# A change to a kernel

A Trainium2 kernel in Tile. Each change is traced through the code before it is run; then its result is given, and at the end why.

## The inputs

From the reference program:

~~~python
D_MODEL = 1024
BATCH = 1
SEQ = 512
DEPTH = 1
ML_HEADS = 4
ML_HEAD_DIM = 128
ML_WIDTH = ML_HEADS * ML_HEAD_DIM
ML_CHUNK = 64
CONV_WIDTH = 4
AT_HEADS = 8
AT_HEAD_DIM = 64
AT_WIDTH = AT_HEADS * AT_HEAD_DIM
MIX_WIDTH = ML_WIDTH + AT_WIDTH
MOBA_BLOCK = 256
MOBA_TOPK = 3
MOBA_QCHUNK = 64
EPS = 1e-6
PROJ_SIZES = (2 * ML_WIDTH, ML_WIDTH, ML_WIDTH, ML_WIDTH, ML_HEADS, ML_HEADS, AT_WIDTH, AT_WIDTH, AT_WIDTH, AT_WIDTH)
PROJ_WIDTH = 4 * ML_WIDTH + ML_WIDTH + 2 * ML_HEADS + 4 * AT_WIDTH
kernel_name = 'hybrid_mlstm_moba_alibi'
_drawn_inputs = setup_inputs
def setup_inputs(seed: int = 0) -> dict:
    key = jax.random.key(seed)
    ks = jax.random.split(key, 12)
    f32 = jnp.float32
    x = jax.random.normal(ks[0], (BATCH, SEQ, D_MODEL), f32)
    norm_w = 1.0 + 0.05 * jax.random.normal(ks[1], (DEPTH, D_MODEL), f32)
    w_in = jax.random.normal(ks[2], (DEPTH, D_MODEL, PROJ_WIDTH), f32) * D_MODEL ** -0.5
    b_igate = 0.1 * jax.random.normal(ks[3], (DEPTH, ML_HEADS), f32)
    b_fgate = jnp.linspace(3.0, 6.0, ML_HEADS, dtype=f32)[None, :] + 0.1 * jax.random.normal(ks[4], (DEPTH, ML_HEADS), f32)
    conv_w = jax.random.normal(ks[5], (DEPTH, CONV_WIDTH, 2 * ML_WIDTH), f32) * CONV_WIDTH ** -0.5
    conv_b = 0.02 * jax.random.normal(ks[6], (DEPTH, 2 * ML_WIDTH), f32)
    mlstm_norm_w = 1.0 + 0.05 * jax.random.normal(ks[7], (DEPTH, ML_WIDTH), f32)
    q_norm_w = 1.0 + 0.05 * jax.random.normal(ks[8], (DEPTH, AT_HEAD_DIM), f32)
    k_norm_w = 1.0 + 0.05 * jax.random.normal(ks[9], (DEPTH, AT_HEAD_DIM), f32)
    w_out = jax.random.normal(ks[10], (DEPTH, MIX_WIDTH, D_MODEL), f32) * MIX_WIDTH ** -0.5
    return {'x': x, 'norm_w': norm_w, 'w_in': w_in, 'b_igate': b_igate, 'b_fgate': b_fgate,
            'conv_w': conv_w, 'conv_b': conv_b, 'mlstm_norm_w': mlstm_norm_w,
            'q_norm_w': q_norm_w, 'k_norm_w': k_norm_w, 'w_out': w_out}
def setup_inputs(seed=0):
    import zlib
    import numpy as np
    out = dict(_drawn_inputs(seed))
    spreads = {}
    factors = {'b_igate': 200.0, 'conv_b': 7.187, 'mlstm_norm_w': 3.007, 'q_norm_w': 8.0, 'k_norm_w': 8.0}
    for name, (base, spread) in spreads.items():
        noise = np.random.default_rng([zlib.crc32(name.encode()), seed]).standard_normal(out[name].shape)
        drawn = base * np.exp(spread * noise) if base else spread * noise
        out[name] = __import__('jax').numpy.asarray(drawn.astype(out[name].dtype))
    for name, factor in factors.items():
        out[name] = (out[name] * factor).astype(out[name].dtype)
    return out
~~~

## The kernel

This version passes the check below.

~~~python
from contextlib import ExitStack
import numpy as np
import concourse.bass as bass
import concourse.tile as tile
from concourse import mybir
from concourse._compat import with_exitstack
from concourse.masks import make_identity
F32 = mybir.dt.float32
F32R = mybir.dt.float32r
AF = mybir.ActivationFunctionType
ALU = mybir.AluOpType
AX = mybir.AxisListType
P = 128
D = 1024
S = 512
NT = S // P
KT = D // P
MLH = 4
ATH = 8
EPS = 1e-6
BIG = 1e30
C_NW, C_CW, C_CB, C_MN, C_QW, C_KW, C_GB = 0, 8, 40, 48, 52, 53, 54
NSMALL = 62
def _chunks():
    r = np.arange
    qk = []
    for h in range(MLH):
        qk.append((r(h * 128, h * 128 + 128), r(512 + h * 128, 512 + h * 128 + 128)))
    return [
        ("zA", np.concatenate([r(2560, 2568), r(2048, 2304)])),
        ("aq", r(2568, 3080)),
        ("ak", r(3080, 3592)),
        ("zB", r(2304, 2560)),
        ("av", r(3592, 4104)),
        ("qk0", np.concatenate([*qk[0], *qk[1]])),
        ("qk1", np.concatenate([*qk[2], *qk[3]])),
        ("mo", r(1536, 2048)),
        ("mv", r(1024, 1536)),
        ("az", r(4104, 4616)),
    ]
SLACK = 150.0
class Engine:
    def __init__(self, plan, eng, rate, fixed):
        self.plan, self.eng, self.rate, self.fixed = plan, eng, rate, fixed
        self.clock, self.table = 0.0, 2
    def __getattr__(self, name):
        fn = getattr(self.eng, name)
        def issue(out, *args, **kw):
            n = 1
            for d in out.shape[1:]:
                n *= d
            cost = n / self.rate + self.fixed
            if name == "activation":
                group = {AF.Exp: 1, AF.Silu: 2, AF.Sigmoid: 3}.get(args[1], self.table)
                if group != self.table:
                    cost += 1300.0
                    self.table = group
            self.clock = max(self.clock, self.plan.now) + cost
            fn(out, *args, **kw)
            return self.clock + SLACK
        return issue
class Plan:
    def __init__(self):
        self.now, self.programs, self.count = 0.0, [], 0
    def add(self, program, rank=5, ready=0.0):
        self.count += 1
        self.programs.append([rank, self.count, program, (ready, None, False)])
        self.programs.sort(key=lambda p: p[:2])
    def run(self, pe_steps=2):
        for p in list(self.programs):
            while True:
                t, cond, pe = p[3]
                if self.now < t or (cond and not cond()) or (pe and pe_steps <= 0):
                    break
                try:
                    r = next(p[2])
                except StopIteration:
                    self.programs.remove(p)
                    break
                pe_steps -= pe
                p[3] = r if isinstance(r, tuple) else (r, None, False)
    def until(self, cond):
        n = 0
        while not cond():
            self.now += 100.0
            self.run()
            n += 1
            assert n < 10000
class Bufs:
    def __init__(self, plan, tiles):
        self.plan, self.free = plan, [[0.0, t] for t in tiles]
    def ok(self, n=1):
        return sum(f <= self.plan.now for f, _ in self.free) >= n
    def get(self):
        self.free.sort(key=lambda f: f[0])
        return self.free.pop(0)[1]
    def put(self, when, *tiles):
        self.free.extend([when, t] for t in tiles)
@with_exitstack
def hybrid_layer(ctx: ExitStack, tc: tile.TileContext, xT, x, w_in, w_out, smalls, out):
    nc = tc.nc
    const = ctx.enter_context(tc.tile_pool(name="const", bufs=1))
    wp = ctx.enter_context(tc.tile_pool(name="wp", bufs=1))
    small = ctx.enter_context(tc.tile_pool(name="small", bufs=2))
    psum = ctx.enter_context(tc.tile_pool(name="psum", bufs=1, space=bass.MemoryType.PSUM))
    ctx.enter_context(tc.manual_schedule())
    plan = Plan()
    act = Engine(plan, nc.scalar, 1.2, 220.0)
    dve = Engine(plan, nc.vector, 0.96, 80.0)
    pool = Engine(plan, nc.gpsimd, 0.3, 100.0)
    def sb(name, shape, dtype=F32):
        return const.tile(shape, dtype, name=name)
    b5 = Bufs(plan, [sb(f"b5_{i}", [P, 1280]) for i in range(6)])
    b2 = Bufs(plan, [sb(f"b2_{i}", [P, S]) for i in range(3)])
    br = Bufs(plan, [sb(f"br_{i}", [P, S], F32R) for i in range(8)])
    banks = Bufs(plan, [psum.tile([P, S], F32, name=f"bank{i}") for i in range(8)])
    KEEP = 3
    def bank_ok():
        return banks.ok(KEEP)
    def pe(t=0.0, cond=None):
        return (t, cond, True)
    def pe_bank(t=0.0):
        return (t, bank_ok, True)
    def when(cond, t=0.0):
        return (t, cond, False)
    def mm(out_, lhsT, rhs, start=True, stop=True):
        n = 1
        for d in rhs.shape[1:]:
            n *= d
        plan.now += n / 2.4 if rhs.dtype == F32R else 4 * max(n, 128) / 2.4
        nc.tensor.matmul(out_, lhsT=lhsT, rhs=rhs, start=start, stop=stop, skip_group_check=True)
    def transpose(out_, in_, idn):
        plan.now += 107.0
        nc.tensor.transpose(out_, in_, idn)
    sm = sb("sm", [P, NSMALL])
    nc.sync.dma_start(sm, smalls)
    pieces = []
    off = 0
    for name, cols in _chunks():
        n = len(cols)
        for kk in range(4):
            pieces.append((name, kk, n, w_in, off))
            off += P * 2 * n
    off = 0
    for half in range(2):
        for kk in range(4):
            pieces.append((f"wo{half}", kk, 512, w_out, off))
            off += P * 2 * 512
    xh = sb("xh", [P, KT, S], F32R)
    xl = sb("xl", [P, KT, S], F32R)
    W = {}
    raws = {}
    nload, nsplit = [0], [0]
    def src_ap(i):
        _, _, n, src, o = pieces[i]
        return bass.AP(tensor=src.tensor, offset=src.offset + o, ap=[[2 * n, P], [1, 2 * n]])
    def pair(t, n):
        return t[:, :2 * n].rearrange("p (k n) -> p k n", k=2)
    def load_w(dst=None):
        i = nload[0]
        if i >= len(pieces) or (dst is None and i - max(nsplit[0], 4) >= 3):
            return
        nload[0] += 1
        if dst is None:
            dst = wp.tile([P, 1024], F32, name="raw", tag="raw", bufs=3)
        n = pieces[i][2]
        nc.sync.dma_start(dst[:, :2 * n], src_ap(i))
        raws[i] = pair(dst, n)
    def g_split(i):
        name, kk, n, _, _ = pieces[i]
        raw = raws.pop(i)
        hi = pair(wp.tile([P, 1024], F32R, name="whi", tag="whi", bufs=6), n)
        lo = pair(wp.tile([P, 1024], F32R, name="wlo", tag="wlo", bufs=6), n)
        t = act.copy(hi, raw)
        yield t
        dve.tensor_tensor(lo, raw, hi.bitcast(F32), op=ALU.subtract)
        W[name, kk] = (hi, lo)
        load_w()
    def split_w():
        i = nsplit[0]
        if i < len(pieces):
            nsplit[0] += 1
            plan.add(g_split(i), rank=1)
    def need_w(name, kk):
        plan.until(lambda: (name, kk) in W)
        return W[name, kk]
    ident = sb("ident", [P, P])
    make_identity(nc, ident)
    mhalf = sb("mhalf", [P, 8])
    nc.gpsimd.memset(mhalf, -0.5)
    dist = sb("dist", [P, S])
    nc.gpsimd.iota(dist, pattern=[[1, S]], base=-384, channel_multiplier=-1,
                   allow_small_or_imprecise_dtypes=True)
    nc.gpsimd.affine_select(out=dist, in_=dist, pattern=[[-1, S]], compare_op=ALU.is_ge, fill=-BIG,
                            base=384, channel_multiplier=1)
    one_col = sb("one_col", [P, 1])
    nc.gpsimd.memset(one_col, 1.0)
    sz = sb("sz", [P, NT, 512])
    tq = sb("tq", [P, NT, 512])
    tk = sb("tk", [P, NT, 512])
    vbuf = sb("vbuf", [P, NT * MLH * 129])
    tv = vbuf[:, :NT * 512].rearrange("p (t n) -> p t n", t=NT)
    mv = vbuf.rearrange("p (t h e) -> p t h e", t=NT, h=MLH)
    cv = [sb(f"cv{i}", [P, 2, 512]) for i in range(2)]
    ot = sb("ot", [P, 4, 512])
    gates = sb("gates", [P, NT, 8])
    rstd = sb("rstd", [P, NT])
    rs2 = sb("rs2", [P, NT])
    rstdb = sb("rstdb", [P, S])
    acol = sb("acol", [P, NT, 4])
    emcol = sb("emcol", [P, NT, 4])
    mrow = sb("mrow", [4, S])
    xps = Bufs(plan, [sb(f"xp{i}", [P, S + 3]) for i in range(2)])
    for _, xp in xps.free:
        nc.gpsimd.memset(xp[:, 0:3], 0.0)
    def cvt(c):
        return cv[c // 2][:, c % 2] if c < 4 else tq[:, c - 4]
    flat = lambda ap: ap.rearrange("p a n -> p (a n)")
    xraw = [flat(tq)[:, 0:1024], flat(tq)[:, 1024:2048], flat(tk)[:, 0:1024], flat(tk)[:, 1024:2048]]
    xtok = [flat(ot)[:, 0:1024], flat(ot)[:, 1024:2048], flat(cv[0]), flat(cv[1])]
    zb = [b5.get() for _ in range(2)]
    def load_x(kk, u):
        nc.sync.dma_start(xraw[kk][:, u * 512:(u + 1) * 512],
                          bass.AP(tensor=xT.tensor, offset=xT.offset + kk * P * 1024 + u * 512,
                                  ap=[[1024, P], [1, 512]]))
    load_x(0, 0)
    load_w(zb[0][:, 0:528])
    load_x(0, 1)
    for kk in range(1, 4):
        load_w(zb[kk // 2][:, (kk % 2) * 528:(kk % 2) * 528 + 528])
        for u in range(2):
            load_x(kk, u)
    for _ in range(3):
        load_w()
    for t in range(NT):
        nc.sync.dma_start(xtok[t], x[t * P:(t + 1) * P, :])
    def split_x(k):
        raw = xraw[k // 2][:, (k % 2) * 512:(k % 2 + 1) * 512]
        nw = sm[:, C_NW + k:C_NW + k + 1]
        act.activation(xh[:, k], raw, AF.Copy, scale=nw)
        dve.scalar_tensor_tensor(xl[:, k], raw, nw, xh[:, k].bitcast(F32), op0=ALU.mult, op1=ALU.subtract)
    for kk in range(4):
        split_x(2 * kk)
        for _ in g_split(kk):
            pass
        nsplit[0] += 1
        split_x(2 * kk + 1)
    b5.put(0.0, *zb)
    act.clock = dve.clock = plan.now
    def mm3(ps, lh, ll, rh, rl, first, last):
        mm(ps, lh, rh, first, False)
        mm(ps, lh, rl, False, False)
        mm(ps, ll, rh, False, last)
    def tok_mm(ps, name, t, k):
        hi, lo = need_w(name, k // 2)
        ts = slice(t * P, (t + 1) * P)
        mm3(ps, xh[:, k, ts], xl[:, k, ts], hi[:, k % 2], lo[:, k % 2], k == 0, k == KT - 1)
    def feat_mm(ps, name, f, k):
        hi, lo = need_w(name, k // 2)
        fs = slice(f * P, (f + 1) * P)
        mm3(ps, hi[:, k % 2, fs], lo[:, k % 2, fs], xh[:, k], xl[:, k], k == 0, k == KT - 1)
    def main_bank():
        plan.until(banks.ok)
        return banks.get()
    def group(g, mul, evac, n=512):
        ps = main_bank()
        for k in range(KT):
            mul(ps[:, :n], k)
            if (g, k) in ((0, 2), (1, 2), (3, 1), (3, 3)):
                split_w()
            plan.run()
        plan.add(evac(ps), rank=0, ready=plan.now + SLACK)
    have = {"q": 0, "k": 0, "v": 0, "conv": 0, "z": 0, "mv": 0, "mo": 0}
    def ev_qk(dst, t, qscale, key):
        def ev(ps):
            yield when(b2.ok)
            sq = b2.get()
            t_ = act.activation(sq, ps, AF.Square)
            yield t_
            st = small.tile([P, 8], F32, name="st", tag="st", bufs=4)
            t_ = dve.tensor_reduce(st, sq.rearrange("p (h d) -> p h d", h=8), axis=AX.X, op=ALU.add)
            t_ += 500.0
            b2.put(t_, sq)
            yield t_
            r = small.tile([P, 8], F32, name="rq", tag="rq", bufs=4)
            pool.tensor_scalar(r, st, rs2[:, t:t + 1], EPS, op0=ALU.mult, op1=ALU.add)
            pool.tensor_tensor(r, r, mhalf, op=ALU.pow)
            yield pool.tensor_scalar(r, r, rstd[:, t:t + 1], qscale, op0=ALU.mult, op1=ALU.mult)
            t_ = dve.tensor_tensor(dst[:, t].rearrange("p (h d) -> p h d", h=8),
                                   ps.rearrange("p (h d) -> p h d", h=8),
                                   r[:, :, None].to_broadcast([P, 8, 64]), op=ALU.mult)
            banks.put(t_, ps)
            yield t_
            have[key] += 1
        return ev
    def ev_scale(dst, t, key, heads=None):
        def ev(ps):
            src = ps if heads is None else ps.rearrange("p (h e) -> p h e", h=heads)
            t_ = act.activation(dst, src, AF.Copy, scale=rstd[:, t:t + 1])
            banks.put(t_, ps)
            yield t_
            have[key] += 1
        return ev
    def ev_conv(c):
        def ev(ps):
            ft = (c // 2) + 4 * (c % 2)
            yield when(xps.ok)
            xp = xps.get()
            t_ = dve.tensor_tensor(xp[:, 3:3 + S], ps, rstdb, op=ALU.mult)
            banks.put(t_, ps)
            yield t_
            y = cvt(c)
            cw = lambda k: sm[:, C_CW + ft * 4 + k:C_CW + ft * 4 + k + 1]
            yield when((lambda: have["A"] == ATH) if c >= 4 else None)
            yield act.activation(y, xp[:, 3:3 + S], AF.Identity, scale=cw(3), bias=sm[:, C_CB + ft:C_CB + ft + 1])
            for k in range(3):
                t_ = dve.scalar_tensor_tensor(y, xp[:, k:k + S], cw(k), y, op0=ALU.mult, op1=ALU.add)
            xps.put(plan.now, xp)
            yield t_
            have["conv"] += 1
        return ev
    def g_rstdb():
        yield pe_bank()
        ps = banks.get()
        for t in range(NT):
            mm(ps[:, t * P:(t + 1) * P], rstd[:, t:t + 1].to_broadcast([P, P]), ident, t == 0, t == NT - 1)
        yield plan.now + SLACK
        banks.put(dve.tensor_copy(rstdb, ps), ps)
    def g_gates():
        for t in range(NT):
            dve.scalar_tensor_tensor(gates[:, t], gates[:, t], rstd[:, t:t + 1], sm[:, C_GB:C_GB + 8],
                                     op0=ALU.mult, op1=ALU.add)
        f = gates[:, :, 4:8]
        g16 = lambda name: small.tile([P, NT, 4], F32, name=name, bufs=1)
        nab, e, z, q, w2, ls = (g16(n) for n in ("nab", "gexp", "gz", "gq", "gw", "gls"))
        yield dve.scalar_tensor_tensor(nab, f, -1.0, f, op0=ALU.mult, op1=ALU.min)
        yield act.activation(e, nab, AF.Exp)
        dve.tensor_scalar(z, e, 2.0, None, op0=ALU.add)
        dve.reciprocal(z, z)
        dve.tensor_tensor(z, z, e, op=ALU.mult)
        dve.tensor_tensor(w2, z, z, op=ALU.mult)
        dve.tensor_scalar(q, w2, 1.0 / 15, None, op0=ALU.mult)
        for c in (13, 11, 9, 7, 5, 3):
            dve.scalar_tensor_tensor(q, q, 1.0 / c, w2, op0=ALU.add, op1=ALU.mult)
        dve.scalar_tensor_tensor(q, q, 1.0, z, op0=ALU.add, op1=ALU.mult)
        dve.tensor_scalar(e, f, 0.0, None, op0=ALU.min)
        t_ = dve.scalar_tensor_tensor(ls, q, -2.0, e, op0=ALU.mult, op1=ALU.add)
        yield when(lambda: b2.ok() and b5.ok())
        fb, stb = b2.get(), b5.get()
        frow, stk = fb[0:4], stb[0:4, :1024].rearrange("p (a n) -> p a n", a=2)
        yield pe_bank(t_)
        pl = banks.get()
        for t in range(NT):
            transpose(pl[0:4, t * P:(t + 1) * P], ls[:, t, :], ident)
        yield plan.now + SLACK
        t_ = dve.tensor_tensor_scan(frow, one_col[0:4, :].to_broadcast([4, S]), pl[0:4, :], 0.0,
                                    op0=ALU.mult, op1=ALU.add)
        banks.put(t_, pl)
        yield pe_bank()
        pi = banks.get()
        for t in range(NT):
            transpose(pi[0:4, t * P:(t + 1) * P], gates[:, t, 0:4], ident)
        yield plan.now + SLACK
        banks.put(dve.tensor_tensor(stk[:, 0], pi[0:4, :], frow, op=ALU.subtract), pi)
        dve.tensor_tensor_scan(mrow, one_col[0:4, :].to_broadcast([4, S]), stk[:, 0], 0.0,
                               op0=ALU.mult, op1=ALU.max)
        t_ = dve.scalar_tensor_tensor(stk[:, 1], frow, -1.0, mrow, op0=ALU.mult, op1=ALU.subtract)
        yield pe_bank(t_)
        pc = banks.get()
        for u in range(2):
            for t in range(NT):
                transpose(pc[:, u * 16 + t * 4:u * 16 + t * 4 + 4], stk[:, u, t * P:(t + 1) * P], ident[0:4, 0:4])
        t_ = plan.now + SLACK
        b2.put(t_, fb)
        b5.put(t_, stb)
        yield t_
        dve.tensor_copy(acol, pc[:, 0:16].rearrange("p (t h) -> p t h", t=NT))
        banks.put(act.activation(emcol, pc[:, 16:32].rearrange("p (t h) -> p t h", t=NT), AF.Exp), pc)
        have["gates"] = 1
    pts = {}
    live = [0]
    have["A"] = have["exp"] = have["at"] = 0
    offs = [0, 128, 384, 768]
    def g_attn(h):
        rank = 5 + h / 100
        hs = slice(h * 64, h * 64 + 64)
        qw, kw = sm[:, C_QW:C_QW + 1], sm[:, C_KW:C_KW + 1]
        yield when(lambda: have["q"] == NT and have["k"] == NT and live[0] < 3 and br.ok(3) and b2.ok()
                   and b5.ok(2) and (h < 2 or h - 2 in pts))
        live[0] += 1
        qs, kh, kl, eh, db, pr = br.get(), br.get(), br.get(), b2.get(), b5.get(), b5.get()
        dq, dk = (db[:, u * 512:u * 512 + 512].rearrange("p (t n) -> p t n", t=NT) for u in range(2))
        tt = []
        for src, dst in ((tq, dq), (tk, dk)):
            tt.append(pool.tensor_copy(dst.rearrange("p t (u n) -> p t u n", u=2),
                                       src[:, :, hs][:, :, None, :].to_broadcast([P, NT, 2, 64])))
        te = pool.tensor_scalar(eh, dist, 2.0 ** -(h + 1), 0.0, op0=ALU.mult, op1=ALU.add)
        mn, sums, rec = (small.tile([P, NT], F32, name=n, tag=n, bufs=4) for n in ("mn", "sums", "rec"))
        done = {"qk": 0, "p": 0, "t": 0}
        at = [0.0]
        def finish(key, t):
            at[0] = max(at[0], t)
            done[key] += 1
        def g_side(src, t0, w, hi, lo, rows):
            yield pe_bank(t0)
            ps = banks.get()
            for t in range(NT):
                transpose(ps[:, t * P:(t + 1) * P], src[:, t], ident)
            yield plan.now + SLACK
            yield act.activation(hi, ps, AF.Copy, scale=w)
            t_ = dve.scalar_tensor_tensor(lo[rows], ps[rows], w[rows], hi[rows].bitcast(F32),
                                          op0=ALU.mult, op1=ALU.subtract)
            banks.put(t_, ps)
            have["A"] += 0.5
            finish("qk", t_)
        def g_tile(i):
            n = P * (i + 1)
            nn = max(n, 256)
            yield pe_bank(max(at[0], te))
            ps = banks.get()
            ts = slice(i * P, (i + 1) * P)
            mm(ps[:, :nn], qs[:, ts], kh[:, :nn], True, False)
            mm(ps[:, :nn], qs[:, ts], kl[:, :nn], False, True)
            yield plan.now + SLACK
            p_ = pr[:, offs[i]:offs[i] + n]
            t_ = dve.tensor_tensor_reduce(p_, ps[:, :n], eh[:, S - n:], scale=-1.0, scalar=BIG,
                                          op0=ALU.add, op1=ALU.min, accum_out=mn[:, i:i + 1])
            banks.put(t_, ps)
            yield t_
            yield act.activation(p_, p_, AF.Exp, scale=-1.0, bias=mn[:, i:i + 1], accum_out=sums[:, i:i + 1])
            have["exp"] += 1
            dve.reciprocal(rec[:, i:i + 1], sums[:, i:i + 1])
            finish("p", dve.tensor_scalar(p_, p_, rec[:, i:i + 1], None, op0=ALU.mult))
        def g_pt(a, blocks, pt):
            yield pe_bank(at[0])
            ps = banks.get()
            n = P * len(blocks)
            for b, (i, j) in enumerate(blocks):
                transpose(ps[:, b * P:(b + 1) * P], pr[:, offs[i] + j * P:offs[i] + (j + 1) * P], ident)
            yield plan.now + SLACK
            t_ = (act.copy, dve.tensor_copy, act.copy)[a](pt[:, 512 * a:512 * a + n], ps[:, :n])
            banks.put(t_, ps)
            finish("t", t_)
        plan.add(g_side(dq, tt[0], qw, qs, qs, slice(64, 128)), rank)
        plan.add(g_side(dk, tt[1], kw, kh, kl, slice(0, 128)), rank)
        yield when(lambda: done["qk"] == 2)
        b5.put(plan.now, db)
        for i in range(NT):
            plan.add(g_tile(i), rank)
        yield when(lambda: done["p"] == NT and b5.ok())
        b2.put(plan.now, eh)
        br.put(plan.now, qs, kh, kl)
        pt = b5.get()
        for a, blocks in enumerate(([(0, 0), (1, 0), (2, 0), (3, 0)],
                                    [(1, 1), (2, 1), (3, 1), (3, 3)],
                                    [(2, 2), (3, 2)])):
            plan.add(g_pt(a, blocks, pt), rank)
        yield when(lambda: done["t"] == 3)
        b5.put(plan.now, pr)
        live[0] -= 1
        pts[h] = (pt, [pt[:, 0:512], pt[:, 512:896], pt[:, 1024:1280], pt[:, 896:1024]], at[0])
        if h % 2 == 0:
            return
        yield when(lambda: h - 1 in pts and have["v"] == NT)
        yield pe_bank(max(pts[h][2], pts[h - 1][2]))
        acc = banks.get()
        for j in range(NT):
            for g in (h - 1, h):
                r0 = 64 * (g % 2)
                mm(acc[r0:r0 + 64, j * P:], tv[:, j, g * 64:g * 64 + 64], pts[g][1][j], j == 0, j == NT - 1)
            plan.now -= 4 * (S - j * P) / 2.4
            if j < NT - 1:
                yield pe()
        b5.put(plan.now, pts[h - 1][0], pts[h][0])
        yield plan.now + SLACK
        banks.put(dve.tensor_copy(ot[:, h // 2], acc), acc)
        have["at"] += 1
    def g_silu():
        yield when(lambda: have["conv"] == 8 and have["exp"] == ATH * NT and have["z"] == 8)
        for t in (cv[0], cv[1], tq):
            yield act.activation(t, t, AF.Silu)
            have["silu"] += 1
        for t in range(NT):
            yield act.activation(sz[:, t], sz[:, t], AF.Silu, scale=rstd[:, t:t + 1])
    def g_sig():
        yield when(lambda: have["mo"] == NT)
        yield act.activation(tk, tk, AF.Sigmoid)
        have["sig"] = 1
    have["silu"] = have["sig"] = have["gates"] = have["mlive"] = have["y"] = 0
    yh, yl = {}, {}
    def put_y(f, src, scale, t_=0.0):
        hi, lo = (br.get(), br.get()) if f < 4 else (xh[:, f - 4], xl[:, f - 4])
        if scale is None:
            yield act.copy(hi, src)
            t_ = dve.tensor_tensor(lo, src, hi.bitcast(F32), op=ALU.subtract)
        else:
            yield act.activation(hi, src, AF.Copy, scale=scale)
            t_ = dve.scalar_tensor_tensor(lo, src, scale, hi.bitcast(F32), op0=ALU.mult, op1=ALU.subtract)
        yh[f], yl[f] = hi, lo
        yield t_
    def g_mlstm(h):
        yield when(lambda: have["gates"] and have["mlive"] < 4 and b5.ok() and len(pts) == ATH)
        have["mlive"] += 1
        wt = b5.get()
        wo = [0, 512, 896, 1152]
        Wt = [wt[:, wo[j]:wo[j] + S - j * P] for j in range(NT)]
        yield pe_bank()
        ps = banks.get()
        mm(ps, ident[0:4, h:h + 1].to_broadcast([4, P]), mrow)
        yield plan.now + SLACK
        for j in range(NT):
            t_ = act.activation(Wt[j], ps[:, j * P:], AF.Exp, scale=-1.0, bias=acol[:, j, h:h + 1])
        banks.put(t_, ps)
        yield t_
        for j in range(NT):
            dg = Wt[j][:, 0:P]
            tw = pool.affine_select(out=dg, in_=dg, pattern=[[1, P]], compare_op=ALU.is_ge, fill=0.0,
                                    base=0, channel_multiplier=-1)
        yield when(lambda: have["silu"] > min(h, 2))
        qT, kT = cvt(2 * h), cvt(2 * h + 1)
        for j in range(NT):
            yield pe_bank()
            ps = banks.get()
            n = S - j * P
            mm(ps[:, :n], kT[:, j * P:(j + 1) * P], qT[:, j * P:])
            yield max(tw, plan.now + SLACK)
            tw = dve.scalar_tensor_tensor(Wt[j], ps[:, :n], 128.0 ** -0.5, Wt[j], op0=ALU.mult, op1=ALU.mult)
            banks.put(tw, ps)
        yield when(lambda: have["mv"] == NT and have["sig"] and b2.ok(), tw)
        gb = b2.get()
        g = gb.rearrange("p (t e) -> p t e", t=NT)
        for pr_ in range(2):
            yield pe_bank()
            acc = banks.get()
            av = acc[:, 0:258].rearrange("p (a e) -> p a e", a=2)
            first = True
            for u in range(2):
                i = 2 * pr_ + u
                if u:
                    yield pe()
                for j in range(i + 1):
                    mm(av[:, u], Wt[j][:, (i - j) * P:(i - j + 1) * P], mv[:, j, h, :], first, u == 1 and j == i)
                    first = False
            yield plan.now + SLACK
            den = small.tile([P, 2], F32, name="den", tag="den", bufs=4)
            dve.tensor_copy(den, av[:, :, 128])
            dve.scalar_tensor_tensor(den, den, -1.0, den, op0=ALU.mult, op1=ALU.max)
            dve.tensor_tensor(den, den, emcol[:, 2 * pr_:2 * pr_ + 2, h], op=ALU.max)
            dve.reciprocal(den, den)
            for u in range(2):
                i = 2 * pr_ + u
                t_ = dve.scalar_tensor_tensor(g[:, i], av[:, u, 0:128], den[:, u:u + 1],
                                              tk[:, i, h * P:(h + 1) * P], op0=ALU.mult, op1=ALU.mult)
            banks.put(t_, acc)
        yield t_
        sq = wt[:, :S]
        yield act.activation(sq, gb, AF.Square)
        st = small.tile([P, NT], F32, name="mst", tag="mst", bufs=4)
        t_ = dve.tensor_reduce(st, sq.rearrange("p (t e) -> p t e", t=NT), axis=AX.X, op=ALU.add)
        b5.put(t_, wt)
        yield t_
        pool.tensor_scalar(st, st, 1.0 / 128, EPS, op0=ALU.mult, op1=ALU.add)
        yield pool.tensor_tensor(st, st, mhalf[:, :NT], op=ALU.pow)
        for i in range(NT):
            t_ = dve.scalar_tensor_tensor(g[:, i], g[:, i], st[:, i:i + 1], sz[:, i, h * P:(h + 1) * P],
                                          op0=ALU.mult, op1=ALU.mult)
        yield pe_bank(t_)
        ps = banks.get()
        for i in range(NT):
            transpose(ps[:, i * P:(i + 1) * P], g[:, i], ident)
        b2.put(plan.now, gb)
        yield plan.now + SLACK
        for t_ in put_y(h, ps, sm[:, C_MN + h:C_MN + h + 1]):
            yield t_
        banks.put(t_, ps)
        have["mlive"] -= 1
        have["y"] += 1
    def ev_z(f):
        z = cv[f // 2][:, f % 2]
        def ev(ps):
            t_ = dve.tensor_tensor(z, ps, rstdb, op=ALU.mult)
            banks.put(t_, ps)
            yield t_
            yield act.activation(z, z, AF.Silu)
            t_ = dve.tensor_tensor(z, z, ot[:, f], op=ALU.mult)
            yield when(lambda: have["proj"], t_)
            for t_ in put_y(4 + f, z, None):
                yield t_
        return ev
    have["proj"] = 0
    ps4 = [banks.get() for _ in range(NT)]
    for kk in range(4):
        for t in range(NT):
            for k in (2 * kk, 2 * kk + 1):
                tok_mm(ps4[t][:, :264], "zA", t, k)
        split_w()
        plan.run()
    def ev_zA(t):
        def ev(ps):
            dve.tensor_copy(gates[:, t], ps[:, 0:8])
            t_ = dve.tensor_copy(sz[:, t, 0:256], ps[:, 8:264])
            banks.put(t_, ps)
            yield t_
            have["z"] += 1
        return ev
    def ev_zB(t):
        def ev(ps):
            t_ = dve.tensor_copy(sz[:, t, 256:512], ps[:, 0:256])
            banks.put(t_, ps)
            yield t_
            have["z"] += 1
        return ev
    def g_stats():
        ss = sb("ss", [P, NT])
        ms = sb("ms", [P, NT])
        for t in range(NT):
            t_ = act.activation(xtok[t], xtok[t], AF.Square, accum_out=ss[:, t:t + 1])
            yield t_
        pool.tensor_scalar(ms, ss, 1.0 / D, EPS, op0=ALU.mult, op1=ALU.add)
        pool.tensor_tensor(rstd, ms, mhalf[:, :NT], op=ALU.pow)
        pool.tensor_tensor(rs2, rstd, rstd, op=ALU.mult)
        t_ = pool.tensor_scalar(rs2, rs2, 1.0 / 64, 0.0, op0=ALU.mult, op1=ALU.add)
        plan.add(g_rstdb(), ready=t_)
        plan.add(g_gates(), ready=t_)
        have["stats"] = 1
        yield t_
    have["stats"] = 0
    for t in range(NT):
        plan.add(ev_zA(t)(ps4[t]), rank=0)
    plan.add(g_stats(), rank=2)
    for h in range(ATH):
        plan.add(g_attn(h), 5 + h / 100)
    plan.add(g_silu())
    plan.add(g_sig())
    for h in range(MLH):
        plan.add(g_mlstm(h))
    def tok_chunk(name, ev, n=512):
        for t in range(NT):
            group(t, lambda ps, k: tok_mm(ps, name, t, k), ev(t), n)
    tok_chunk("aq", lambda t: ev_qk(tq, t, 0.125, "q"))
    tok_chunk("ak", lambda t: ev_qk(tk, t, 1.0, "k"))
    tok_chunk("zB", ev_zB, 256)
    tok_chunk("av", lambda t: ev_scale(tv[:, t], t, "v"))
    for c in range(8):
        group(c % 4, lambda ps, k: feat_mm(ps, f"qk{c // 4}", c % 4, k), ev_conv(c))
    plan.until(lambda: have["A"] == ATH)
    tok_chunk("mo", lambda t: ev_scale(tk[:, t], t, "mo"))
    plan.until(lambda: have["at"] == 4)
    nc.gpsimd.memset(mv[:, :, :, 128:129], 1.0)
    tok_chunk("mv", lambda t: ev_scale(mv[:, t, :, 0:128], t, "mv", MLH))
    plan.until(lambda: have["silu"] == 3)
    for f in range(4):
        group(f, lambda ps, k: feat_mm(ps, "az", f, k), ev_z(f))
    have["proj"] = 1
    def out_mm(ps, half, t, k):
        plan.until(lambda: k in yh)
        hi, lo = need_w(f"wo{half}", k // 2)
        ts = slice(t * P, (t + 1) * P)
        mm3(ps, yh[k][:, ts], yl[k][:, ts], hi[:, k % 2], lo[:, k % 2], k == 0, k == KT - 1)
    xres = []
    plan.until(lambda: have["y"] == MLH)
    for half in range(2):
        r = tk if half else tq
        for t in range(NT):
            nc.sync.dma_start(r[:, t], x[t * P:(t + 1) * P, half * 512:half * 512 + 512])
        xres.append([r[:, t] for t in range(NT)])
    def ev_out(half, t):
        def ev(ps):
            o = xres[half][t]
            t_ = dve.tensor_tensor(o, ps, o, op=ALU.add)
            banks.put(t_, ps)
            nc.sync.dma_start(out[t * P:(t + 1) * P, half * 512:half * 512 + 512], o)
            yield t_
        return ev
    ps4 = [main_bank() for _ in range(NT)]
    for ks in ((0, 1, 2, 3), (4, 5, 6, 7)):
        for t in range(NT):
            for k in ks:
                out_mm(ps4[t], 0, t, k)
                plan.run()
        for _ in range(2):
            split_w()
    for t in range(NT):
        plan.add(ev_out(0, t)(ps4[t]), rank=0, ready=plan.now + SLACK)
    for t in range(NT):
        ps = main_bank()
        for k in range(KT):
            out_mm(ps, 1, t, k)
            plan.run()
        plan.add(ev_out(1, t)(ps), rank=0, ready=plan.now + SLACK)
    plan.until(lambda: not plan.programs)
def kernel(x, norm_w, w_in, b_igate, b_fgate, conv_w, conv_b, mlstm_norm_w, q_norm_w, k_norm_w, w_out):
    import concourse.bacc as bacc
    from concourse.bass_utils import run_bass_kernel_spmd
    x2 = np.ascontiguousarray(np.asarray(x)[0])
    xT = np.ascontiguousarray(x2.T).reshape(4, 2, P, S).transpose(0, 2, 1, 3)
    def pack(w):
        n = w.shape[1]
        return np.ascontiguousarray(w.reshape(4, 2, P, n).transpose(0, 2, 1, 3)).reshape(-1)
    w0 = np.asarray(w_in)[0]
    wi = np.concatenate([pack(w0[:, cols]) for _, cols in _chunks()])
    wo0 = np.asarray(w_out)[0]
    wo = np.concatenate([pack(wo0[:, :512]), pack(wo0[:, 512:])])
    col = lambda a, n: np.asarray(a).reshape(n, P).T
    cw = np.asarray(conv_w)[0].reshape(4, 8, P).transpose(2, 1, 0).reshape(P, 32)
    dup = lambda a: np.concatenate([np.asarray(a)[0]] * 2)[:, None]
    gb = np.tile(np.concatenate([np.asarray(b_igate)[0], np.asarray(b_fgate)[0]])[None], (P, 1))
    smalls = np.concatenate([col(norm_w, 8), cw, col(conv_b, 8), col(mlstm_norm_w, 4),
                             dup(q_norm_w), dup(k_norm_w), gb], axis=1)
    nc = bacc.Bacc("TRN2", target_bir_lowering=False, num_devices=1)
    arrays, args = {}, []
    for name, a in (("xT", xT), ("x", x2), ("w_in", wi), ("w_out", wo), ("smalls", smalls)):
        a = np.ascontiguousarray(a)
        arrays[f"in_{name}_dram"] = a
        args.append(nc.dram_tensor(f"in_{name}_dram", a.shape, mybir.dt.from_np(a.dtype),
                                   kind="ExternalInput").ap())
    args.append(nc.dram_tensor("out_0_dram", (S, D), F32, kind="ExternalOutput").ap())
    with tile.TileContext(nc) as tc:
        hybrid_layer(tc, *args)
    r = run_bass_kernel_spmd(nc, [arrays], core_ids=[0])
    return r.results[0]["out_0_dram"][None]
~~~

## The check

Each version is built for the chip and then run in the instruction-level simulator with its race detector on. The run must end, and the outputs must be finite and agree with the reference within bounds. A version can fail by a data race, a semaphore race, a deadlock, NaN or inf, wrong values, a read of memory that it has not written, or a refusal by the build. The simulator fills memory that was never written with NaN and refuses most reads of bytes that still belong to an earlier tile. Tile gives a tile its slot at its first write; tiles of one tag take their slots in the order in which the code first writes them, while other ready work may be reordered; a deadlock over slots is found when the kernel is built. The race detector takes semaphore waits and drains, with what follows from them, as order. Queue order serves between TensorE's matmuls and transposes, except in the row-tile case below; on another engine it does not order a compute instruction's write after an earlier compute instruction's read, whatever the distance. It also counts as data races, when nothing orders them, two engines on one PSUM bank and 32-partition quadrant, reads included; two matmuls from different row tiles of one tiling mode into one bank and quadrant; and two Pool instructions in which different Q7 cores both read or both write the same 16 partitions, the cores being counted from each operand's start partition. A wait on an engine's compute instruction covers its earlier compute instructions. Most reads of SBUF or PSUM bytes last written under another tensor's name are refused, padding included.

## Change 1, to the kernel above

~~~diff
--- before.py
+++ after.py
@@ -42,7 +42,7 @@
 class Engine:
     def __init__(self, plan, eng, rate, fixed):
         self.plan, self.eng, self.rate, self.fixed = plan, eng, rate, fixed
-        self.clock, self.table = 0.0, 2
+        self.clock, self.table = 0.0, 1
     def __getattr__(self, name):
         fn = getattr(self.eng, name)
         def issue(out, *args, **kw):
@@ -134,6 +134,15 @@
         nc.tensor.transpose(out_, in_, idn)
     sm = sb("sm", [P, NSMALL])
     nc.sync.dma_start(sm, smalls)
+    zero = sb("zero", [P, S], mybir.dt.bfloat16)
+    nc.vector.memset(zero, 0.0)
+    warm = sb("warm", [P, 1])
+    nc.vector.memset(warm, 0.0)
+    nc.scalar.activation(warm, warm, AF.Exp)
+    wb = banks.get()
+    for _ in range(9):
+        nc.tensor.matmul(wb, lhsT=zero[:, 0:P], rhs=zero, start=True, stop=True)
+    banks.put(0.0, wb)
     pieces = []
     off = 0
     for name, cols in _chunks():
@@ -166,13 +175,12 @@
         n = pieces[i][2]
         nc.sync.dma_start(dst[:, :2 * n], src_ap(i))
         raws[i] = pair(dst, n)
-    def g_split(i):
+    def g_split(i, copy=act.copy):
         name, kk, n, _, _ = pieces[i]
         raw = raws.pop(i)
         hi = pair(wp.tile([P, 1024], F32R, name="whi", tag="whi", bufs=6), n)
         lo = pair(wp.tile([P, 1024], F32R, name="wlo", tag="wlo", bufs=6), n)
-        t = act.copy(hi, raw)
-        yield t
+        yield copy(hi, raw)
         dve.tensor_tensor(lo, raw, hi.bitcast(F32), op=ALU.subtract)
         W[name, kk] = (hi, lo)
         load_w()
@@ -209,7 +217,12 @@
     rstdb = sb("rstdb", [P, S])
     acol = sb("acol", [P, NT, 4])
     emcol = sb("emcol", [P, NT, 4])
-    mrow = sb("mrow", [4, S])
+    mrow2 = sb("mrow2", [36, S], F32R)
+    nc.gpsimd.memset(mrow2.bitcast(F32), 0.0)
+    sel = sb("sel", [36, MLH, P], F32R)
+    for h in range(MLH):
+        nc.vector.tensor_tensor(sel[:, h], ident[0:36, h:h + 1].to_broadcast([36, P]),
+                                ident[0:36, 32 + h:33 + h].to_broadcast([36, P]), op=ALU.add)
     xps = Bufs(plan, [sb(f"xp{i}", [P, S + 3]) for i in range(2)])
     for _, xp in xps.free:
         nc.gpsimd.memset(xp[:, 0:3], 0.0)
@@ -241,12 +254,12 @@
         dve.scalar_tensor_tensor(xl[:, k], raw, nw, xh[:, k].bitcast(F32), op0=ALU.mult, op1=ALU.subtract)
     for kk in range(4):
         split_x(2 * kk)
-        for _ in g_split(kk):
+        for _ in g_split(kk, dve.tensor_copy):
             pass
         nsplit[0] += 1
         split_x(2 * kk + 1)
     b5.put(0.0, *zb)
-    act.clock = dve.clock = plan.now
+    plan.now = act.clock = dve.clock = 5500.0
     def mm3(ps, lh, ll, rh, rl, first, last):
         mm(ps, lh, rh, first, False)
         mm(ps, lh, rl, False, False)
@@ -344,10 +357,13 @@
             dve.scalar_tensor_tensor(q, q, 1.0 / c, w2, op0=ALU.add, op1=ALU.mult)
         dve.scalar_tensor_tensor(q, q, 1.0, z, op0=ALU.add, op1=ALU.mult)
         dve.tensor_scalar(e, f, 0.0, None, op0=ALU.min)
-        t_ = dve.scalar_tensor_tensor(ls, q, -2.0, e, op0=ALU.mult, op1=ALU.add)
+        t_ = dve.scalar_tensor_tensor(ls, q, -2.0, e, op0=ALU.mult, op1=ALU.add) + 2000.0
         yield when(lambda: b2.ok() and b5.ok())
         fb, stb = b2.get(), b5.get()
         frow, stk = fb[0:4], stb[0:4, :1024].rearrange("p (a n) -> p a n", a=2)
+        yield when(b2.ok)
+        mb = b2.get()
+        mrow = mb[0:4]
         yield pe_bank(t_)
         pl = banks.get()
         for t in range(NT):
@@ -364,55 +380,84 @@
         banks.put(dve.tensor_tensor(stk[:, 0], pi[0:4, :], frow, op=ALU.subtract), pi)
         dve.tensor_tensor_scan(mrow, one_col[0:4, :].to_broadcast([4, S]), stk[:, 0], 0.0,
                                op0=ALU.mult, op1=ALU.max)
-        t_ = dve.scalar_tensor_tensor(stk[:, 1], frow, -1.0, mrow, op0=ALU.mult, op1=ALU.subtract)
+        t_ = dve.scalar_tensor_tensor(stk[:, 1], frow, -1.0, mrow, op0=ALU.mult, op1=ALU.subtract) + 2000.0
+        act.copy(mrow2[0:4], mrow)
+        dve.tensor_tensor(mrow2[32:36], mrow, mrow2[0:4].bitcast(F32), op=ALU.subtract)
         yield pe_bank(t_)
         pc = banks.get()
         for u in range(2):
             for t in range(NT):
                 transpose(pc[:, u * 16 + t * 4:u * 16 + t * 4 + 4], stk[:, u, t * P:(t + 1) * P], ident[0:4, 0:4])
         t_ = plan.now + SLACK
-        b2.put(t_, fb)
+        b2.put(t_, fb, mb)
         b5.put(t_, stb)
         yield t_
         dve.tensor_copy(acol, pc[:, 0:16].rearrange("p (t h) -> p t h", t=NT))
         banks.put(act.activation(emcol, pc[:, 16:32].rearrange("p (t h) -> p t h", t=NT), AF.Exp), pc)
         have["gates"] = 1
     pts = {}
-    live = [0]
     have["A"] = have["exp"] = have["at"] = 0
     offs = [0, 128, 384, 768]
-    def g_attn(h):
-        rank = 5 + h / 100
-        hs = slice(h * 64, h * 64 + 64)
+    def g_pair(p):
+        rank = 5 + p / 100
+        yield when(lambda: have["q"] == NT and have["k"] == NT and br.ok(6) and (p < 2 or 2 * p - 3 in pts))
+        qs, kh, kl = ([br.get() for _ in range(2)] for _ in range(3))
         qw, kw = sm[:, C_QW:C_QW + 1], sm[:, C_KW:C_KW + 1]
-        yield when(lambda: have["q"] == NT and have["k"] == NT and live[0] < 3 and br.ok(3) and b2.ok()
-                   and b5.ok(2) and (h < 2 or h - 2 in pts))
-        live[0] += 1
-        qs, kh, kl, eh, db, pr = br.get(), br.get(), br.get(), b2.get(), b5.get(), b5.get()
-        dq, dk = (db[:, u * 512:u * 512 + 512].rearrange("p (t n) -> p t n", t=NT) for u in range(2))
-        tt = []
-        for src, dst in ((tq, dq), (tk, dk)):
-            tt.append(pool.tensor_copy(dst.rearrange("p t (u n) -> p t u n", u=2),
-                                       src[:, :, hs][:, :, None, :].to_broadcast([P, NT, 2, 64])))
+        mine, other = (slice(0, 64), slice(64, 128)), (slice(64, 128), slice(0, 64))
+        done = []
+        def turn(src):
+            ps = banks.get()
+            for t in range(NT):
+                transpose(ps[:, t * P:(t + 1) * P], src[:, t, p * P:(p + 1) * P], ident)
+            have["A"] += 1
+            return ps
+        def g_q():
+            yield pe_bank()
+            ps = turn(tq)
+            yield plan.now + SLACK
+            for u in range(2):
+                r = mine[u]
+                t_ = act.activation(qs[u][r], ps[r], AF.Copy, scale=qw[r])
+            yield t_
+            for u in range(2):
+                r = mine[u]
+                t_ = dve.scalar_tensor_tensor(qs[u][other[u]], ps[r], qw[r], qs[u][r].bitcast(F32),
+                                              op0=ALU.mult, op1=ALU.subtract)
+            banks.put(t_, ps)
+            done.append(t_)
+        def g_k():
+            yield pe_bank()
+            ps = turn(tk)
+            yield plan.now + SLACK
+            for u in range(2):
+                r = mine[u]
+                t_ = act.activation(kh[u][r], ps[r], AF.Copy, scale=kw[r])
+            yield t_
+            for u in range(2):
+                r = mine[u]
+                act.activation(kh[u][other[u]], ps[r], AF.Copy, scale=kw[r])
+                dve.scalar_tensor_tensor(kl[u][r], ps[r], kw[r], kh[u][r].bitcast(F32),
+                                         op0=ALU.mult, op1=ALU.subtract)
+                t_ = dve.tensor_copy(kl[u][other[u]], kl[u][r].bitcast(F32))
+            t_ = max(t_, act.clock + SLACK)
+            banks.put(t_, ps)
+            done.append(t_)
+        plan.add(g_q(), rank)
+        plan.add(g_k(), rank)
+        yield when(lambda: len(done) == 2)
+        for u in range(2):
+            plan.add(g_attn(2 * p + u, qs[u], kh[u], kl[u], max(done)), rank + u / 200)
+    def g_attn(h, qs, kh, kl, t0):
+        rank = 5 + h / 200
+        yield when(lambda: b2.ok() and b5.ok() and (h < 2 or h - 2 in pts))
+        eh, pr = b2.get(), b5.get()
         te = pool.tensor_scalar(eh, dist, 2.0 ** -(h + 1), 0.0, op0=ALU.mult, op1=ALU.add)
         mn, sums, rec = (small.tile([P, NT], F32, name=n, tag=n, bufs=4) for n in ("mn", "sums", "rec"))
-        done = {"qk": 0, "p": 0, "t": 0}
-        at = [0.0]
+        done = {"p": 0, "t": 0}
+        at = [t0]
         def finish(key, t):
             at[0] = max(at[0], t)
             done[key] += 1
-        def g_side(src, t0, w, hi, lo, rows):
-            yield pe_bank(t0)
-            ps = banks.get()
-            for t in range(NT):
-                transpose(ps[:, t * P:(t + 1) * P], src[:, t], ident)
-            yield plan.now + SLACK
-            yield act.activation(hi, ps, AF.Copy, scale=w)
-            t_ = dve.scalar_tensor_tensor(lo[rows], ps[rows], w[rows], hi[rows].bitcast(F32),
-                                          op0=ALU.mult, op1=ALU.subtract)
-            banks.put(t_, ps)
-            have["A"] += 0.5
-            finish("qk", t_)
         def g_tile(i):
             n = P * (i + 1)
             nn = max(n, 256)
@@ -441,10 +486,6 @@
             t_ = (act.copy, dve.tensor_copy, act.copy)[a](pt[:, 512 * a:512 * a + n], ps[:, :n])
             banks.put(t_, ps)
             finish("t", t_)
-        plan.add(g_side(dq, tt[0], qw, qs, qs, slice(64, 128)), rank)
-        plan.add(g_side(dk, tt[1], kw, kh, kl, slice(0, 128)), rank)
-        yield when(lambda: done["qk"] == 2)
-        b5.put(plan.now, db)
         for i in range(NT):
             plan.add(g_tile(i), rank)
         yield when(lambda: done["p"] == NT and b5.ok())
@@ -457,7 +498,6 @@
             plan.add(g_pt(a, blocks, pt), rank)
         yield when(lambda: done["t"] == 3)
         b5.put(plan.now, pr)
-        live[0] -= 1
         pts[h] = (pt, [pt[:, 0:512], pt[:, 512:896], pt[:, 1024:1280], pt[:, 896:1024]], at[0])
         if h % 2 == 0:
             return
@@ -506,7 +546,7 @@
         Wt = [wt[:, wo[j]:wo[j] + S - j * P] for j in range(NT)]
         yield pe_bank()
         ps = banks.get()
-        mm(ps, ident[0:4, h:h + 1].to_broadcast([4, P]), mrow)
+        mm(ps, sel[:, h], mrow2)
         yield plan.now + SLACK
         for j in range(NT):
             t_ = act.activation(Wt[j], ps[:, j * P:], AF.Exp, scale=-1.0, bias=acol[:, j, h:h + 1])
@@ -627,9 +667,9 @@
     have["stats"] = 0
     for t in range(NT):
         plan.add(ev_zA(t)(ps4[t]), rank=0)
-    plan.add(g_stats(), rank=2)
-    for h in range(ATH):
-        plan.add(g_attn(h), 5 + h / 100)
+    plan.add(g_stats(), rank=2, ready=22000.0)
+    for p in range(ATH // 2):
+        plan.add(g_pair(p), 5 + p / 100)
     plan.add(g_silu())
     plan.add(g_sig())
     for h in range(MLH):
@@ -652,11 +692,12 @@
     for f in range(4):
         group(f, lambda ps, k: feat_mm(ps, "az", f, k), ev_z(f))
     have["proj"] = 1
-    def out_mm(ps, half, t, k):
+    def out_mm(ps, half, t, k, c0=0, c1=512):
         plan.until(lambda: k in yh)
         hi, lo = need_w(f"wo{half}", k // 2)
         ts = slice(t * P, (t + 1) * P)
-        mm3(ps, yh[k][:, ts], yl[k][:, ts], hi[:, k % 2], lo[:, k % 2], k == 0, k == KT - 1)
+        mm3(ps[:, :c1 - c0], yh[k][:, ts], yl[k][:, ts], hi[:, k % 2, c0:c1], lo[:, k % 2, c0:c1],
+            k == 0, k == KT - 1)
     xres = []
     plan.until(lambda: have["y"] == MLH)
     for half in range(2):
@@ -664,12 +705,12 @@
         for t in range(NT):
             nc.sync.dma_start(r[:, t], x[t * P:(t + 1) * P, half * 512:half * 512 + 512])
         xres.append([r[:, t] for t in range(NT)])
-    def ev_out(half, t):
+    def ev_out(half, t, c0=0, c1=512):
         def ev(ps):
-            o = xres[half][t]
-            t_ = dve.tensor_tensor(o, ps, o, op=ALU.add)
-            banks.put(t_, ps)
-            nc.sync.dma_start(out[t * P:(t + 1) * P, half * 512:half * 512 + 512], o)
+            o = xres[half][t][:, c0:c1]
+            t_ = dve.tensor_tensor(o, ps[:, :c1 - c0], o, op=ALU.add)
+            banks.put(t_, ps)
+            nc.sync.dma_start(out[t * P:(t + 1) * P, half * 512 + c0:half * 512 + c1], o)
             yield t_
         return ev
     ps4 = [main_bank() for _ in range(NT)]
@@ -683,11 +724,13 @@
     for t in range(NT):
         plan.add(ev_out(0, t)(ps4[t]), rank=0, ready=plan.now + SLACK)
     for t in range(NT):
-        ps = main_bank()
-        for k in range(KT):
-            out_mm(ps, 1, t, k)
-            plan.run()
-        plan.add(ev_out(1, t)(ps), rank=0, ready=plan.now + SLACK)
+        cols = ((0, 512),) if t < NT - 1 else ((0, 256), (256, 512))
+        for c0, c1 in cols:
+            ps = main_bank()
+            for k in range(KT):
+                out_mm(ps, 1, t, k, c0, c1)
+                plan.run()
+            plan.add(ev_out(1, t, c0, c1)(ps), rank=0, ready=plan.now + SLACK)
     plan.until(lambda: not plan.programs)
 def kernel(x, norm_w, w_in, b_igate, b_fgate, conv_w, conv_b, mlstm_norm_w, q_norm_w, k_norm_w, w_out):
     import concourse.bacc as bacc
~~~

### Trace

1. The hunks, in order.
 - `Engine.table` starts at 1. This is a Python cost only.
 - New `zero` [128,512] bf16, `warm` [128,1], one Exp, and nine matmuls into bank `wb`.
 - `g_split` takes a `copy` argument. The first four pieces use `dve.tensor_copy`.
 - `mrow` becomes `mrow2` [36,512] F32R plus `sel` [36,4,128] F32R. A temporary `mrow` comes from b2.
 - `plan.now = act.clock = dve.clock = 5500.0`.
 - `g_gates`: two +2000 delays, an extra b2 buffer `mb`, and writes to `mrow2`.
 - `g_attn` is split into `g_pair` (six br buffers, two banks) and `g_attn`. The Pool copies and `live` go.
 - The mLSTM broadcast matmul uses `sel` and `mrow2`.
 - `g_stats` is added with `ready=22000.0`.
 - The last output tile is split into column halves.

2. Warm-up. `nc.vector.memset(zero, 0.0)` writes all bytes before the matmuls read. `warm` is zeroed before the Exp. Each matmul has `start=True`, N=512, one bank. `banks.put(0.0, wb)` returns it, and later groups start with first=True. This closes.

3. Space, in bytes per partition with 32-byte padding.
 - sm 256, b5 30720, b2 6144, br 16384, xh and xl 32768, raw/whi/wlo 61440: 147712.
 - ident 512, mhalf 32, dist 2048, one_col 32, sz/tq/tk 24576, vbuf 8256, cv 8192, ot 8192: 199552.
 - gates 128, rstd and rs2 64, rstdb 2048, acol and emcol 128, xp 4160, ss and ms 64: 206144.
 - mrow2 2048, sel 2048, zero 1024, warm 32: 211296.
 - small pool: st 128, rq 128, six gate tiles 384, mn/sums/rec 384, den 128, mst 128: 212576.
 The Trainium skill's SBUF page gives about 208 KiB usable, which is 212992. The total fits by only a few hundred bytes, a narrow margin.

4. `sel` and `mrow2`. For each h, `sel[:, h]` is the sum of ident columns h and 32+h over 36 rows, so it is 1 at rows h and 32+h. The Pool memset covers rows 4..31 of `mrow2`. `act.copy(mrow2[0:4], mrow)` writes the high part. The DVE write to `mrow2[32:36]` has both inputs starting at partition 0 and the output on a quadrant start. The product is hi+lo of row h. Values and operands close.

5. Pair arithmetic. `turn` transposes columns p*128..p*128+127, so rows 0..63 hold head 2p and rows 64..127 head 2p+1. `qs[u]` holds hi on `mine[u]` and lo on the other half. `kh` and `kl` hold the same part on both halves. The product is (qhi+qlo)(kh+kl), as before. `qw` and `kw` are duplicated over both halves by `dup`. `have["A"] += 1` twice for each of four pairs gives 8 = ATH.

6. Could buffers lock? br has 8 and a pair takes 6, so pair p+1 waits until both heads of pair p put theirs back after their tiles. `g_gates` holds `fb` and `stb` while waiting for `mb`. The other two b2 buffers can be `eh` of two heads, each released once tiles are done and one b5 is free. Held then are stb, two pr and at most the pts of one finished pair, which is five of six, so one head proceeds. No cycle appears.

7. Now the moved clock and `ready=22000.0`. `g_stats` is the only writer of `rs2` and `rstd`. The reader is `pool.tensor_scalar(r, st, rs2[:, t:t + 1], EPS, ...)` in `ev_qk`. Its yields wait for b2 and for times only. `have["stats"]` is set, but nothing in `ev_qk` tests it. Question: does `g_stats` get its Pool lines issued before the first `ev_qk` reaches that read?

8. The model clock to the first aq group. Start 5500. zA issues 4*4*2*3 = 96 matmuls of 264/2.4 = 110, giving 16060. Do aq weights add waits? Piece 4 is split at 8140 and done at the run at 10780. Piece 5 is done at 13420 and piece 6 at 16060. Piece 7 starts at 16060 with t about 17283 and is done at the run at 17340, while k=6 needs it from 19900. No `until` advances the clock. Four banks are free, so `main_bank` adds nothing. Group t=0 is 8 steps of 3*512/2.4 = 640 and ends at 21180. `ev_qk(0)` is ready at 21330.

9. Group t=1, run after each k:
 - k=0, now 21820: `ev_qk(0)` gets `sq` and issues Square. ACT clock 22467, resume 22617. `g_stats` is not ready (22000).
 - k=1, now 22460: `g_stats` issues its first square. ACT clock 23540, resume 23690.
 - k=2, now 23100: `ev_qk(0)` issues the reduce, with resume 23100+88+150+500 = 23838. Piece 9's copy takes the ACT clock to 24613.
 - k=3, now 23740: `g_stats` issues its second square. ACT clock 25687, resume 25837.
 - k=4, now 24380: `ev_qk(0)`, rank 0, resumes and issues the Pool op reading `rs2[:, 0:1]`, then one reading `rstd[:, 0:1]`.
 At that moment two of four squares have been issued. The Pool writes of `rstd` and `rs2` come after the fourth, past 26000.

10. Could the program before the change have had the same order? There zA starts at 0 and ends at 10560, and `g_stats` has no ready time. Squares go out about every 1280 from 11200, so the Pool lines come near 16320, before `ev_qk(0)` reaches its read after 18000. The change moves zA by 5500 but holds stats to 22000, which reverses the order.

11. Can the builder or hardware repair it? The order is fixed by the Python generators: the read of `rs2` is traced before any write to it, so no dependency can point to the later write. No other line writes `rs2` or `rstd`, and nothing aliases them. It is not a race: the read comes first in program order, and Tile makes the later write wait for it.

12. Remaining places. The last tile's halves use `ps[:, :256]` with columns 0..255 and 256..511. Each has its own bank and start flag, and the output slices match. `mm(ps, sel[:, h], mrow2)` has K=36 on both sides. These close.

13. Weighing. The space margin is thin but adds up as fitting. The read of `rs2` before any write, at model time 24380, follows from fixed arithmetic on every schedule, so it ranks first. The forecast is a refusal of a read of never-written memory. A NaN would be the same fault seen later.

Verdict before the run: it reads memory that it has not written, or goes out of bounds (chance of passing: 6 in 100).

### Result

The version read memory that it had not written, or went out of bounds.

~~~text
RuntimeError: Attempt to read data for sbuf tensor rs2_135 (id: 41) accessed memory that's uninitialized
~~~

## Trying a fix

Steps 7 to 9 found this fault. The refused tensor `rs2_135` is `rs2`, read by `ev_qk(0)` at model time 24380, before `g_stats` writes it, because of `ready=22000.0`. The repair must make every `ev_qk` wait for `have["stats"]`; waiting before `sq` also holds back no buffer.

~~~diff
--- before.py
+++ after.py
@@ -287,5 +287,5 @@
     def ev_qk(dst, t, qscale, key):
         def ev(ps):
-            yield when(b2.ok)
+            yield when(lambda: have["stats"] and b2.ok())
             sq = b2.get()
             t_ = act.activation(sq, ps, AF.Square)
~~~

`have["stats"]` is set only after the Pool writes of `rstd` and `rs2` are issued, so both reads now follow them. `g_stats` needs no bank or b2 buffer, so no cycle forms; about two projection banks wait longer while eight exist. The `rstd` and `rstdb` readers in later chunks remain far behind. The remaining risk is a fault after the first message, in the paired attention. Chance of passing: 82 in 100.

The patched version passed the check.

The run confirms the guard, and the narrow space margin holds; no chip ran the patched version. It cures the fault but orders more than needed: Square and the reduce, which read neither `rs2` nor `rstd`, lose their overlap with `g_stats`. "holds back no buffer" is false: each waiting `ev_qk` keeps its PSUM bank. The read of `rstdb` in `ev_conv` is still protected by timing alone; its guard would need a flag set after the copy in `g_rstdb`, which comes later than `have["stats"]`. `ev_scale` is held by the banks in the patched version: the eight `aq` and `ak` groups take all eight, and no `ev_qk` puts one back before `have["stats"]` is set.

## Why change 1 failed

The rule, from the code and the check: in program order most reads of SBUF or PSUM must follow a write of the same bytes under the same tensor's name. Before the change only timing protected the read. With no `ready` time, the Pool lines of `g_stats` go out at 18240 and the read at 18880, one pass later. By the code a chip would be harmed too, reading whatever bytes stood in the tensor; not run.

The trace in hindsight. The forecast before the run was right, by the real cause. Steps 7 to 9 decided it, and their clock values recount correctly.

Step 10 is false in "Squares go out about every 1280 from 11200" and "the Pool lines come near 16320". The squares go out at 11200, 13120, 15040 and 16320, and the Pool lines follow at 18240. Its conclusion stands, but with a margin of one 640 pass.

The patched version keeps the lines of steps 3 to 6 and 12. Its pass settles that the space total builds and that the buffers do not lock in this schedule. Step 6 had assumed, without showing it, "at most the pts of one finished pair".

To carry over. When a change moves a hand-written schedule's clock or adds a `ready` time, list each reader of what the delayed generator writes, and check that it waits on a flag set after those writes, or on a buffer that is put back only after them. Where model time alone orders the two, recount it.
